# A change to a kernel

A Trainium2 kernel in Tile. Each change is traced through the code before it is run; then its result is given, and at the end why.

## The inputs

From the reference program:

~~~python
D_MODEL = 1024
BATCH = 1
SEQ = 2048
DEPTH = 1
GRID_W = 64
D_MIX = D_MODEL
D_ATT = D_MIX // 2
D_HG = D_MIX - D_ATT
ATT_HEADS = 8
ATT_HEAD_DIM = D_ATT // ATT_HEADS
HG_HEADS = 4
HG_HEAD_DIM = D_HG // HG_HEADS
WIN_ROWS_MAX = 8
WIN_COLS = 16
Q_BLOCK_W = 16
K_BLOCK_W = 32
HG_CHUNK = 64
IN_WIDTHS = (D_ATT, D_ATT, D_ATT, D_ATT, D_HG, D_HG, D_HG, D_HG, D_HG)
D_IN = sum(IN_WIDTHS)
LN_EPS = 1e-5
RMS_EPS = 1e-6
DEEPNORM_ALPHA = (2.0 * DEPTH) ** 0.25
DEEPNORM_BETA = (8.0 * DEPTH) ** -0.25
kernel_name = "hymba_natten_hgrn2_deepnorm_encoder"
_first_inputs = setup_inputs
_narrow_inputs = setup_inputs
~~~

The reference program's inputs, by name, type and shape:

~~~text
x: float32 [1, 2048, 1024]
w_in: float32 [1, 1024, 4608]
b_in: float32 [1, 4608]
rpb: float32 [1, 8, 15, 31]
lb_fwd_logits: float32 [2, 512]
lb_bwd_logits: float32 [2, 512]
hg_norm_gain: float32 [1, 512]
w_out: float32 [1, 1024, 1024]
b_out: float32 [1, 1024]
ln_gain: float32 [1, 1024]
ln_bias: float32 [1, 1024]
~~~

## The kernel

This version passes the check below. Parts that the changes do not touch are left out, as marked.

~~~python
from contextlib import ExitStack
import numpy as np
import concourse.bacc as _bacc
import concourse.bass as bass
import concourse.tile as tile
from concourse import mybir
from concourse.bass_utils import run_bass_kernel_spmd
from concourse.masks import make_identity
F32 = mybir.dt.float32
F32R = mybir.dt.float32r
I32 = mybir.dt.int32
U8 = mybir.dt.uint8
AF = mybir.ActivationFunctionType
ALU = mybir.AluOpType
P = 128
T = 2048
D = 1024
ROWS, COLS = 32, 64
TB = 512
NTB = T // TB
KT = D // P
ATT_HEADS, DH = 8, 64
HG_HEADS = 4
NCHUNK = 36
LEVELS = (1, 2, 4, 8, 16, 32, 64)
HC = 64
BUFS = dict(
    ST=3, PP=1, PX=1, ks=1, vt=2, km=3, qm=3, A=2, kt=2, ub=3, op=4, AH=1, dec=6, Sf=4, Sb=5, ms=2,
    hgry=2, hgra=2, sums=3, rs=3, mx=4, nm=4, stats=4, mv=2, va=2, nmr=2, lny=2, lna=2)
NEWTON = dict(hgr=16, ln=2)
V_TAGS = ("kt", "kt", "vt", "vt", "A", "A", "ks")
ALPHA = 2.0 ** 0.25
LN_EPS = 1e-5
RMS_EPS = 1e-6
NEG = -1e30
WIN_C0 = (0, 8, 24, 40)
WIN_W = (24, 32, 32, 24)
GROUP_RC = ((0, 1, 2), (1, 2, 3, 4), (3, 4, 5, 6), (5, 6, 7))
GROUP_VAR = (0, 1, 1, 2)
# ... lines 40 to 57 left out
def _build():
    nc = _bacc.Bacc("TRN2", target_bir_lowering=False, num_devices=1)
    def din(name, shape):
        return nc.dram_tensor("in_%s_dram" % name, shape, F32, kind="ExternalInput").ap()
    x_in = din("x", (T, D))
    xT_in = din("xT", (KT, P, T))
    w_in = din("w_in", (NCHUNK, P, KT, P))
    b_in = din("b_in", (P, NCHUNK))
    bias_in = din("rpb", (4, 3, 4, P, 2, 512))
    lb_in = din("lb", (P, 2, 2, HG_HEADS))
    gain_in = din("gain", (P, HG_HEADS))
    wo_in = din("w_out", (KT, P, D))
    vec_in = din("vecs", (3, P, D))
    out = nc.dram_tensor("out_0_dram", (T, D), F32, kind="ExternalOutput").ap()
    with tile.TileContext(nc) as tc, ExitStack() as top:
        cp = top.enter_context(tc.tile_pool(name="consts", bufs=1))
        xwp = top.enter_context(tc.tile_pool(name="xw", bufs=16))
        wp = top.enter_context(tc.tile_pool(name="w", bufs=2))
        rawp = top.enter_context(tc.tile_pool(name="raw", bufs=5))
        hp = top.enter_context(tc.tile_pool(name="h", bufs=18))
        pp = top.enter_context(tc.tile_pool(name="psum", bufs=2, space=bass.MemoryType.PSUM))
        wkp = top.enter_context(tc.tile_pool(name="wk", bufs=1))
        dr = top.enter_context(tc.tile_pool(name="dram", bufs=1, space=bass.MemoryType.DRAM))
        def ps_tile(tag, name):
            return pp.tile([P, 512], F32, tag=tag, name=name, bufs={"pj": 2, "lv": 2, "ms": 4}[tag])
        def wk(tag, shape, dtype=F32):
            return wkp.tile(shape, dtype, tag=tag, name=tag, bufs=BUFS[tag])
        def h_tile(name):
            return hp.tile([P, TB], F32, tag="h", name=name)
        ident = cp.tile([P, P], F32, name="ident")
        b_sb = cp.tile([P, NCHUNK], F32, name="b_sb")
        bs_sb = cp.tile([P, NCHUNK], F32, name="bs_sb")
        gain_sb = cp.tile([P, HG_HEADS], F32, name="gain_sb")
        def first_consts():
            make_identity(nc, ident)
            nc.sync.dma_start(out=b_sb, in_=b_in)
            nc.vector.tensor_scalar(out=bs_sb, in0=b_sb, scalar1=0.5, scalar2=None, op0=ALU.mult)
            nc.vector.tensor_scalar(out=b_sb[:, 0:4], in0=b_sb[:, 0:4], scalar1=0.125, scalar2=None, op0=ALU.mult)
            nc.sync.dma_start(out=gain_sb, in_=gain_in)
        issued = [None]
        def in_order(i):
            if issued[0] is not None:
                tc.add_manual_dep(i.ins, issued[0].ins.name, mybir.DependencyInfo(mybir.DependencyClass.NoSync, mybir.DependencyReason.DATA), reason="order")
            issued[0] = i
        def mm(out, lhsT, rhs, start, stop, **kw):
            in_order(nc.tensor.matmul(out, lhsT=lhsT, rhs=rhs, start=start, stop=stop, **kw))
        def transpose(out, in_):
            in_order(nc.tensor.transpose(out=out, in_=in_, identity=ident))
        last_split = [None]
        def after_x(i):
            tc.add_manual_dep(i.ins, last_split[0].ins.name, mybir.DependencyInfo(mybir.DependencyClass.NoSync, mybir.DependencyReason.DATA), reason="order")
        def split(dst, raw, scale=None):
            hi, lo = dst[:, 0], dst[:, 1]
            if scale is None:
                nc.scalar.copy(out=hi, in_=raw)
                last_split[0] = nc.vector.tensor_tensor(out=lo, in0=raw, in1=hi.bitcast(F32), op=ALU.subtract)
            else:
                nc.scalar.activation(hi, raw, AF.Copy, scale=scale)
                nc.vector.scalar_tensor_tensor(out=lo, in0=raw, scalar=scale, in1=hi.bitcast(F32), op0=ALU.mult, op1=ALU.subtract)
        def load_x(tb):
            tiles = []
            for kt in range(KT):
                raw = rawp.tile([P, TB], F32, tag="raw", name="xraw")
                nc.sync.dma_start(out=raw, in_=xT_in[kt, :, tb * TB:(tb + 1) * TB])
                t = xwp.tile([P, 2, TB], F32R, tag="xw", name="xt")
                split(t, raw)
                tiles.append(t)
            return tiles
        def first_loads():
            w = wp.tile([P, 2, KT, P], F32R, tag="w", name="wt")
            wraw = [rawp.tile([P, KT // 2, P], F32, tag="raw", name="wraw") for _ in range(2)]
            tiles = []
            for kt in range(KT):
                if kt % 2 == 0:
                    i, o = kt // 4, kt % 4
                    part = wraw[i][:, o:o + 2]
                    nc.sync.dma_start(out=part, in_=w_in[16, :, kt:kt + 2])
                    nc.vector.tensor_copy(out=w[:, 0, kt:kt + 2], in_=part)
                    nc.vector.tensor_tensor(out=w[:, 1, kt:kt + 2], in0=part, in1=w[:, 0, kt:kt + 2].bitcast(F32), op=ALU.subtract)
                raw = rawp.tile([P, TB], F32, tag="raw", name="xraw")
                (nc.scalar if kt < FIRST else nc.sync).dma_start(out=raw, in_=xT_in[kt, :, 0:TB])
                t = xwp.tile([P, 2, TB], F32R, tag="xw", name="xt")
                split(t, raw)
                tiles.append(t)
            return w, tiles
        FIRST = 0
        def load_w(c):
            w = wp.tile([P, 2, KT, P], F32R, tag="w", name="wt")
            for i in range(2):
                raw = rawp.tile([P, KT // 2, P], F32, tag="raw", name="wraw")
                nc.sync.dma_start(out=raw, in_=w_in[c, :, i * 4:i * 4 + 4])
                split(w[:, :, i * 4:i * 4 + 4], raw, 0.125 if c < 4 else None)
            return w
        def nat(ap):
            return ap.rearrange("p (r c) -> p r c", c=COLS)
        def evac_plain(ps, c, view=None):
            t = h_tile("hp")
            if view is None:
                nc.scalar.activation(t, ps, AF.Identity, bias=b_sb[:, c:c + 1])
            elif view == "q":
                nc.scalar.activation(t.rearrange("p (c r) -> p r c", r=8), nat(ps), AF.Identity, bias=b_sb[:, c:c + 1])
            else:
                nc.scalar.activation(
                    t.rearrange("p (a c r) -> p a r c", a=2, r=4),
                    ps.rearrange("p (a r c) -> p a r c", a=2, r=4),
                    AF.Identity, bias=b_sb[:, c:c + 1])
            return t
        def evac_tanh(ps, c):
            t = h_tile("ht")
            nc.scalar.activation(t, ps, AF.Tanh, bias=bs_sb[:, c:c + 1], scale=0.5)
            return t
        def evac_silu(ps, c):
            t = evac_tanh(ps, c)
            u = h_tile("hu")
            nc.scalar.activation(u, ps, AF.Identity, bias=bs_sb[:, c:c + 1], scale=0.5)
            nc.vector.scalar_tensor_tensor(out=u, in0=t, scalar=1.0, in1=u, op0=ALU.add, op1=ALU.mult)
            return u
        def spill(t, name):
            d = dr.tile([P, t.shape[1]], F32, name=name)
            nc.gpsimd.dma_start(out=d, in_=t)
            return d
        def newton_rsqrt(x, n, name):
            y = wk(name + "y", [P, NEWTON[name]])[:, 0:n]
            a = wk(name + "a", [P, NEWTON[name]])[:, 0:n]
            nc.vector.tensor_scalar(out=a.bitcast(I32), in0=x.bitcast(I32), scalar1=1, scalar2=None, op0=ALU.logical_shift_right)
            nc.vector.tensor_scalar(out=y.bitcast(I32), in0=a.bitcast(I32), scalar1=-1.0, scalar2=float(0x5F3759DF), op0=ALU.mult, op1=ALU.add)
            for _ in range(3):
                nc.vector.tensor_tensor(out=a, in0=y, in1=y, op=ALU.mult)
                nc.vector.scalar_tensor_tensor(out=a, in0=a, scalar=-0.5, in1=x, op0=ALU.mult, op1=ALU.mult)
                nc.vector.scalar_tensor_tensor(out=y, in0=a, scalar=1.5, in1=y, op0=ALU.add, op1=ALU.mult)
            return y
        cat = [[dr.tile([P, TB], F32, name="cat%d_%d" % (k, b)) for b in range(NTB)] for k in range(KT)]
        units = [("hg", u) for u in range(4)] + [("att", u) for u in range(4)]
        todo = [(half, kind, u) for half in range(2) for kind, u in units]
        xts = {}
        def unit_cols(kind, u):
            if kind == "hg":
                return [("q", 16 + u), ("zf", 20 + u), ("zb", 24 + u), ("v", 28 + u), ("g", 32 + u)]
            return [("q", u), ("k", 4 + u), ("v", 8 + u), ("g", 12 + u)]
        def project_unit(n, got):
            half, kind, u = todo[n]
            cols = unit_cols(kind, u)
            tbs = (0, 1) if half == 0 else (2, 3)
            if n == len(todo) - 1:
                jobs = [(col, tb) for tb in tbs for col in cols]
            else:
                jobs = [(col, tb) for col in cols for tb in tbs]
                if n in (0, 8):
                    jobs[1], jobs[2] = jobs[2], jobs[1]
                if n == 7:
                    jobs[-3], jobs[-2] = jobs[-2], jobs[-3]
            ws = {}
            if n == 0:
                ws[16], xts[0] = first_loads()
                first_consts()
            def key(job):
                (_, c), tb = job
                return (c, tb) if n == len(todo) - 1 else c
            for m, job in enumerate(jobs):
                for job2 in jobs[m:m + 2]:
                    if key(job2) not in ws:
                        ws[key(job2)] = load_w(job2[0][1])
                    if job2[1] not in xts:
                        xts[job2[1]] = load_x(job2[1])
                (what, c), tb = job
                w, xt = ws[key(job)], xts[tb]
                ps = ps_tile("pj", "pj")
                for kt in range(KT):
                    for i, (a, b) in enumerate(((0, 0), (0, 1), (1, 0))):
                        mm(ps, w[:, a, kt], xt[kt][:, b], kt == 0 and i == 0, kt == KT - 1 and i == 2)
                        if not (kt == KT - 1 and i == 2):
                            yield 1
                if what in ("zf", "zb"):
                    got[what, tb] = evac_tanh(ps, c)
                elif what == "g":
                    got[what, tb] = evac_silu(ps, c)
                elif kind == "hg":
                    got[what, tb] = evac_plain(ps, c)
                else:
                    got[what, tb] = evac_plain(ps, c, what)
                yield 1
        def mix(t, left, right, B, lo, n):
            a = t[:, left, lo:lo + n]
            ap = [list(a.ap[0]), [2 * B, n // (2 * B)], [(right - left) * TB + B, 2], [1, B]]
            return bass.AP(tensor=a.tensor, offset=a.offset, ap=ap)
        class HG:
            pass
        def hg_phase1(u, tb, h, st):
            q, tf, tbk, vT = h["q", tb], h["zf", tb], h["zb", tb], h["v", tb]
            ST = wk("ST", [P, 4, TB], F32)
            PP = wk("PP", [P, 2, TB], F32)
            PX = wk("PX", [P, 2, TB], F32)
# ... lines 250 to 252 left out
            ks = wk("ks", [P, TB], F32)
            nc.vector.tensor_tensor(out=ks, in0=ST[:, 0], in1=ST[:, 3], op=ALU.add)
            pv = ps_tile("ms", "pv")
            for c in range(4):
                transpose(pv[:, c * P:(c + 1) * P], vT[:, c * P:(c + 1) * P])
            vt = wk("vt", [P, 4, P], F32)
            nc.scalar.copy(out=vt.rearrange("p a b -> p (a b)"), in_=pv)
            yield 1
            AH = wk("AH", [P, 4, HC], F32)
            pd = ps_tile("lv", "pdiag")[:, 0:4 * HC].rearrange("p (c t) -> p c t", c=4)
# ... lines 263 to 272 left out
            for l, B in enumerate(LEVELS):
# ... lines 274 to 284 left out
                else:
                    A = wk("A", [P, 4, P], F32)
# ... lines 287 to 310 left out
                pk = ps_tile("ms", "pk")
# ... lines 312 to 317 left out
            pu = ps_tile("ms", "pu").rearrange("p (c t) -> p c t", c=4)
            for c in range(4):
                mm(pu[:, c], kts[0][:, c], vt[:, c], True, True)
            pub = ps_tile("ms", "pub").rearrange("p (c t) -> p c t", c=4)
# ... lines 322 to 326 left out
            po = ps_tile("ms", "po").rearrange("p (c t) -> p c t", c=4)
            S = st.Sf
            for c in range(4):
                mm(po[:, c], A[:, c], vt[:, c], c == 0, S is None and c == 0, skip_group_check=True)
            for c in range(4):
# ... lines 332 to 338 left out
                S = Sn
# ... lines 340 to 344 left out
        def hg_back(tb, r, st, ms):
            op, ub, Qg = r["op"], r["ub"], r["Qg"]
            S = st.Sb
            hi = 4 if S is not None else 3
            pb = ps_tile("ms", "pb").rearrange("p (c t) -> p c t", c=4)
            for c in (3, 2, 1, 0):
                if S is not None:
# ... lines 352 to 354 left out
                    S = Sn
                else:
                    S = ub[:, c]
# ... lines 358 to 362 left out
        def hg_norm(rs, ms):
            nc.vector.tensor_scalar(out=ms, in0=ms, scalar1=1.0 / P, scalar2=RMS_EPS, op0=ALU.mult, op1=ALU.add)
            inv = newton_rsqrt(ms.rearrange("p b c -> p (b c)"), 4 * NTB, "hgr")
            for tb in (3, 2, 1, 0):
                op = rs[tb]["op"]
                nc.vector.tensor_tensor(out=op, in0=op, in1=inv[:, 4 * tb:4 * tb + 4].unsqueeze(2).to_broadcast([P, 4, P]), op=ALU.mult)
        def hg_gate(u, tb, r):
            pt = ps_tile("ms", "pt")
            for c in range(4):
                transpose(pt[:, c * P:(c + 1) * P], r["op"][:, c])
            nc.vector.scalar_tensor_tensor(out=r["g"], in0=pt, scalar=gain_sb[:, u:u + 1], in1=r["g"], op0=ALU.mult, op1=ALU.mult)
            nc.gpsimd.dma_start(out=cat[4 + u][tb], in_=r["g"])
        hg_saved = {}
        deferred = []
        def hg_unit(half, u, h, ahead):
            st = HG()
            st.Sb = None
            if half == 0:
                st.Sf = None
                for tb in (0, 1):
                    r = yield from hg_phase1(u, tb, h, st)
                    dk = cp.tile([P, 2, 4], F32, name="dk%d_%d" % (u, tb))
# ... lines 385 to 421 left out
        TAIL = 5
        HG_WEIGHT = {0: 24, 1: 24 + 4}
        att_saved = {}
        def att_unit(half, u, h, ahead, by_group):
            if half == 0:
                rc0, nrc, groups = 0, 3, (0,)
                srcs = {}
                att_saved[u] = dict(
                    q=spill(h["q", 1], "sq%d" % u),
                    k1=spill(h["k", 1], "sk%d" % u), v1=spill(h["v", 1], "sv%d" % u),
                    k0=spill(h["k", 0][:, 256:512], "sk0%d" % u), v0=spill(h["v", 0][:, 256:512], "sv0%d" % u))
            else:
# ... lines 434 to 436 left out
                def reload(n):
                    t = h_tile("r" + n)
                    nc.sync.dma_start(out=t, in_=s[n])
                    h[n, 1] = t
                reload("q")
                for n in ("k", "v"):
                    t0 = h_tile("r0" + n)
                    nc.sync.dma_start(out=t0[:, 0:256], in_=s[n + "0"])
                    t1 = h_tile("r1" + n)
                    nc.sync.dma_start(out=t1, in_=s[n + "1"])
                    srcs[n, 1] = t0[:, 0:256]
                    h[n, 1] = t1
# ... lines 449 to 451 left out
            KL = wk("ST", [P, 7, 256], F32R)
            QS, ready = {}, set()
            V = {}
            def prep_q(g):
                q = h["q", g]
                QA = wk("km", [P, TB], F32R)
                QB = wk("qm", [P, TB], F32R)
                nc.scalar.copy(out=QA[A], in_=q[A])
                nc.scalar.copy(out=QB[Bh], in_=q[Bh])
                nc.vector.tensor_tensor(out=QA[Bh], in0=q[A], in1=QA[A].bitcast(F32), op=ALU.subtract)
                nc.vector.tensor_tensor(out=QB[A], in0=q[Bh], in1=QB[Bh].bitcast(F32), op=ALU.subtract)
                QS[g] = (QA, QB)
            def part(n, rc):
                if (n, rc) in srcs:
                    return srcs[n, rc]
                return h[n, rc // 2][:, (rc % 2) * 256:(rc % 2) * 256 + 256]
            def prep_k(rc):
                i = rc - rc0
                k = part("k", rc)
                nc.scalar.copy(out=K1A[A, i], in_=k[A])
                nc.scalar.copy(out=K1B[Bh, i], in_=k[Bh])
                nc.vector.tensor_tensor(out=KL[A, i], in0=k[A], in1=K1A[A, i].bitcast(F32), op=ALU.subtract)
                nc.vector.tensor_tensor(out=KL[Bh, i], in0=k[Bh], in1=K1B[Bh, i].bitcast(F32), op=ALU.subtract)
            def prep_v(rc):
                i = rc - rc0
                v = part("v", rc)
                V[i] = wk(V_TAGS[i], [P, 4, P])
                pv = ps_tile("ms", "pvw").rearrange("p (j e) -> p j e", j=4)
                for j in range(4):
                    n = 4 * WIN_W[j]
                    transpose(pv[0:n, j], v[:, 4 * WIN_C0[j]:4 * WIN_C0[j] + n])
                nc.scalar.copy(out=V[i][:, 1:3], in_=pv[:, 1:3])
                nc.scalar.copy(out=V[i][0:96, 0:4:3], in_=pv[0:96, 0:4:3])
            items = [(j, g) for g in groups for j in range(4)] if by_group else [(j, g) for j in range(4) for g in groups]
            state = {}
            table = [None, None, 0]
# ... lines 488 to 515 left out
            def turn(j, g):
                nch, n = len(GROUP_RC[g]), 4 * WIN_W[j]
                PTs = []
                for hd in range(2):
                    sb = state[j, g][hd]
                    pt = ps_tile("ms", "ptr")
                    for ch in range(nch):
                        transpose(pt[0:n, ch * P:(ch + 1) * P], sb[:, ch * n:(ch + 1) * n])
                    PT = wk("op", [P, 4, P])
                    nc.scalar.copy(out=PT[0:n, 0:nch].rearrange("p a b -> p (a b)"), in_=pt[0:n, 0:nch * P])
                    PTs.append(PT)
                state[j, g] = PTs
            def weigh(j, g):
                nch, n, i0 = len(GROUP_RC[g]), 4 * WIN_W[j], GROUP_RC[g][0] - rc0
                PTs = state.pop((j, g))
                po = ps_tile("ms", "pov")
                for ch in range(nch):
                    for hd, hh in ((0, A), (1, Bh)):
                        mm(po[hh, 0:P], V[i0 + ch][0:n, j, hh], PTs[hd][0:n, ch], ch == 0, ch == nch - 1)
                nc.vector.tensor_tensor(
                    out=nat(h["g", g])[:, :, 16 * j:16 * j + 16].rearrange("p r c -> p c r"), in0=po[:, 0:P].rearrange("p (c r) -> p c r", r=8),
                    in1=nat(h["g", g])[:, :, 16 * j:16 * j + 16].rearrange("p r c -> p c r"), op=ALU.mult)
                if j == 3:
                    nc.gpsimd.dma_start(out=cat[u][g], in_=h["g", g])
            def prep(g):
                if g not in QS:
                    prep_q(g)
                    new = []
                    for rc in GROUP_RC[g]:
                        if rc not in ready:
                            ready.add(rc)
                            prep_k(rc)
                            new.append(rc - rc0)
                    nc.sync.dma_start(out=K1A[Bh, new[0]:new[-1] + 1].bitcast(F32), in_=K1A[A, new[0]:new[-1] + 1].bitcast(F32))
                    nc.sync.dma_start(out=K1B[A, new[0]:new[-1] + 1].bitcast(F32), in_=K1B[Bh, new[0]:new[-1] + 1].bitcast(F32))
            def main():
# ... lines 552 to 556 left out
                for i in range(len(items) + 2):
                    if i < len(items):
                        prep(items[i][1])
                        scores(*items[i])
                        for rc in GROUP_RC[items[i][1]]:
                            if rc not in placed:
                                placed.add(rc)
                                yield 1
                                prep_v(rc)
                    if ahead is not None and i >= len(items) - 1:
                        ahead()
                    yield 1
# ... lines 569 to 573 left out
                    yield 1
            return (lambda: prep(groups[0])), main
        ATT_WEIGHT = {0: 3 + 3 * 6, 1: 7 + 3 * 14}
        def gate_consts():
            lb_sb = cp.tile([P, 2, 2, HG_HEADS], F32, name="lb_sb")
            nc.sync.dma_start(out=lb_sb, in_=lb_in)
            lbm = cp.tile([P, 2, HG_HEADS], F32, name="lbm")
            after_x(nc.vector.tensor_tensor(out=lbm, in0=lb_sb[:, :, 0], in1=lb_sb[:, :, 1], op=ALU.max))
            lbe = cp.tile([P, 2, 2, HG_HEADS], F32, name="lbe")
            for l in range(2):
                nc.vector.tensor_tensor(out=lbe[:, :, l], in0=lb_sb[:, :, l], in1=lbm, op=ALU.subtract)
            nc.scalar.activation(lbe, lbe, AF.Exp)
            nc.vector.tensor_tensor(out=lbm, in0=lbe[:, :, 0], in1=lbe[:, :, 1], op=ALU.add)
            nc.vector.reciprocal(out=lbm, in_=lbm)
            nc.vector.tensor_tensor(out=lbm, in0=lbe[:, :, 0], in1=lbm, op=ALU.mult)
            fb = cp.tile([P, 2, HG_HEADS], F32, name="fb")
            nc.vector.tensor_scalar(out=fb, in0=lbm, scalar1=-0.5, scalar2=0.5, op0=ALU.mult, op1=ALU.add)
            fa = cp.tile([P, 2, HG_HEADS], F32, name="fa")
            nc.vector.tensor_scalar(out=fa, in0=lbm, scalar1=0.5, scalar2=0.5, op0=ALU.mult, op1=ALU.add)
            fn = cp.tile([P, 2, HG_HEADS], F32, name="fn")
            nc.vector.tensor_scalar(out=fn, in0=fb, scalar1=-1.0, scalar2=None, op0=ALU.mult)
            masks = cp.tile([P, len(LEVELS) - 1, HC], U8, name="masks")
            idh = cp.tile([P, HC], F32, name="idh")
            pi = wk("mx", [P, 1], I32)
            fi = wk("kt", [P, HC], I32)
            nc.gpsimd.iota(pi, pattern=[[0, 1]], base=0, channel_multiplier=1)
            nc.gpsimd.iota(fi, pattern=[[1, HC]], base=0, channel_multiplier=0)
            after_x(nc.vector.tensor_scalar(out=pi, in0=pi, scalar1=HC - 1, scalar2=None, op0=ALU.bitwise_and))
            after_x(nc.vector.tensor_scalar(out=fi, in0=fi, scalar1=HC - 1, scalar2=None, op0=ALU.bitwise_and))
            eqs = wk("vt", [P, len(LEVELS), HC])
            for l in range(len(LEVELS)):
                sh = wk("A", [P, HC], I32)
                nc.vector.tensor_scalar(out=sh, in0=fi, scalar1=l, scalar2=None, op0=ALU.logical_shift_right)
                sp_ = wk("nm", [P, 1], I32)
                nc.vector.tensor_scalar(out=sp_, in0=pi, scalar1=l, scalar2=None, op0=ALU.logical_shift_right)
                shf = wk("op", [P, HC])
                nc.vector.tensor_copy(out=shf, in_=sh)
                pf = wk("mx", [P, 1])
                nc.vector.tensor_copy(out=pf, in_=sp_)
                nc.vector.tensor_scalar(out=eqs[:, l], in0=shf, scalar1=pf, scalar2=None, op0=ALU.is_equal)
            nc.vector.tensor_copy(out=idh, in_=eqs[:, 0])
            for l in range(len(LEVELS) - 1):
                nc.vector.tensor_tensor(out=masks[:, l], in0=eqs[:, l + 1], in1=eqs[:, l], op=ALU.subtract)
            return masks, idh, fa, fb, fn
        LEAD = 24
        gots = [{} for _ in todo]
        sizes = [2 * len(unit_cols(kind, u)) * 3 * KT for _, kind, u in todo]
        ends = np.cumsum(sizes)
        def all_fillers():
            for n in range(len(todo)):
                yield from project_unit(n, gots[n])
            yield from out_first()
        wo = {}
        first_half = []
        def load_wo(dh):
            for kt in range(KT):
                raw = rawp.tile([P, 512], F32, tag="raw", name="woraw")
                nc.sync.dma_start(out=raw, in_=wo_in[kt, :, dh * 512:(dh + 1) * 512])
                t = xwp.tile([P, 2, 512], F32R, tag="xw", name="wo")
                split(t, raw)
                wo[kt, dh] = t
        def out_first():
            load_wo(0)
            ct = load_cat(0)
            first_half.append(ct)
            for tt in range(4):
                ps = ps_tile("pj", "yp0")
                for kt in range(KT):
                    for i, (a, b) in enumerate(((0, 0), (0, 1), (1, 0))):
                        mm(ps, ct[kt][a][:, tt * P:(tt + 1) * P], wo[kt, 0][:, b], kt == 0 and i == 0, kt == KT - 1 and i == 2)
                        if not (kt == KT - 1 and i == 2):
                            yield 1
                y = h_tile("yh")
                nc.scalar.copy(out=y, in_=ps)
                first_half.append(y)
                yield 1
        def load_cat(tb, tags=None):
            ct = []
            for kt in range(KT):
                raw = rawp.tile([P, TB], F32, tag="raw", name="craw")
                nc.sync.dma_start(out=raw, in_=cat[kt][tb])
                hi = hp.tile([P, TB], F32R, tag="h", name="chi")
# ... lines 656 to 658 left out
                else:
                    if kt % 4 == 0:
                        lo4 = wp.tile([P, 4, TB], F32R, tag="w", name="clo")
# ... lines 662 to 666 left out
        pos = 0
        def advance(to):
            nonlocal pos
            while pos + 1 <= to:
                if next(fill, None) is None:
                    break
                pos += 1
# ... lines 674 to 677 left out
        def begin(n):
            half, kind, u = todo[n]
            ahead = None
            if n + 1 < len(todo) and todo[n + 1][1] == "att":
                def ahead():
                    need = [(w, 2 * todo[n + 1][0] + i) for w in "qkv" for i in range(2 if n + 2 < len(todo) else 1)]
                    if n + 1 in begun or any(k not in gots[n + 1] for k in need):
                        return
                    begin(n + 1)
            if kind == "hg":
                begun[n] = hg_unit(half, u, gots[n], ahead)
                return
            early, main = att_unit(half, u, gots[n], ahead, n == len(todo) - 1)
            begun[n] = main()
            early()
        for n, (half, kind, u) in enumerate(todo):
# ... lines 694 to 699 left out
            if n + 2 < len(todo):
                end = ends[n + 1] + LEAD
            elif n + 2 == len(todo):
                end = ends[n] + 96 + LEAD
            else:
                end = ends[n] + 96
            seen = 0.0
# ... lines 707 to 719 left out
        CLO = ("km", "qm", "ub", "op", "kt", "vt", "A", "op")
# ... lines 721 to 724 left out
        def load_pair(k):
            if (k // 2) % 2 == 0:
                t = wk("ST", [P, 2, D])
            else:
                t = wp.tile([P, 2, D], F32, tag="w", name="xpair")
            pairs[k] = t
            nc.sync.dma_start(out=t, in_=x_in[k * 2 * P:(k + 1) * 2 * P, :].rearrange("(a p) d -> p a d", p=P))
            for a in range(2):
                nc.vector.scalar_tensor_tensor(out=t[:, a], in0=t[:, a], scalar=ALPHA, in1=vec01[:, 0], op0=ALU.mult, op1=ALU.add)
# ... lines 734 to 736 left out
        nc.sync.dma_start(out=vec2, in_=vec_in[2])
        def normalise(rs):
            n = len(rs)
            last = rs[-1][1] == T - P
# ... lines 741 to 760 left out
        for tb in range(NTB):
# ... lines 762 to 765 left out
            for tt in range(4):
# ... lines 767 to 779 left out
                        ps = ps_tile("pj", "yp")[:, 0:c1 - c0]
# ... lines 781 to 789 left out
                stats = stats[:, 0:D // (cuts[-1] - cuts[-2])]
                waiting.append((r, r0, stats))
                if len(waiting) == 2 or (tb == NTB - 1 and tt >= 2):
                    normalise(waiting)
                    waiting = []
    return nc
def kernel(x, w_in, b_in, rpb, lb_fwd_logits, lb_bwd_logits, hg_norm_gain, w_out, b_out, ln_gain, ln_bias):
    x = np.asarray(x)
    w_in, b_in, rpb = np.asarray(w_in), np.asarray(b_in), np.asarray(rpb)
# ... lines 799 to 802 left out
    bias = np.full((4, 3, 4, P, 2, 512), NEG, np.float32)
    for (var, j), (dr, dc, ok) in _bias_index().items():
# ... lines 805 to 807 left out
    arrays = {
        "x": x2,
        "xT": np.ascontiguousarray(x2.T).reshape(KT, P, T),
        "w_in": np.ascontiguousarray(w_in[0].reshape(KT, P, NCHUNK, P).transpose(2, 1, 0, 3)),
        "b_in": np.ascontiguousarray(b_in[0].reshape(NCHUNK, P).T),
        "rpb": bias,
        "lb": np.ascontiguousarray(lb.reshape(2, 2, HG_HEADS, P).transpose(3, 0, 1, 2)),
        "gain": np.ascontiguousarray(np.asarray(hg_norm_gain)[0].reshape(HG_HEADS, P).T),
# ... lines 816 to 822 left out
~~~

## The check

Each version is built for the chip and then run in the instruction-level simulator with its race detector on. The run must end, and the outputs must be finite and agree with the reference within bounds. A version can fail by a data race, a semaphore race, a deadlock, NaN or inf, wrong values, a read of memory that it has not written, or a refusal by the build. The simulator fills memory that was never written with NaN and refuses most reads of bytes that still belong to an earlier tile. Tile gives a tile its slot at its first write; tiles of one tag take their slots in the order in which the code first writes them, while other ready work may be reordered; a deadlock over slots is found when the kernel is built.

## Change 1, to the kernel above

~~~diff
--- before.py
+++ after.py
@@ -26,9 +26,11 @@
 HC = 64
 BUFS = dict(
     ST=3, PP=1, PX=1, ks=1, vt=2, km=3, qm=3, A=2, kt=2, ub=3, op=4, AH=1, dec=6, Sf=4, Sb=5, ms=2,
-    hgry=2, hgra=2, sums=3, rs=3, mx=4, nm=4, stats=4, mv=2, va=2, nmr=2, lny=2, lna=2)
+    hgry=2, hgra=2, sums=3, rs=3, mx=4, nm=4, stats=4, mv=2, va=2, nmr=2, bvg=2, lny=2, lna=2)
 NEWTON = dict(hgr=16, ln=2)
+HB = 17
 V_TAGS = ("kt", "kt", "vt", "vt", "A", "A", "ks")
+V_COLS = ((28, 32), (29, 33), (30, 34), (31, 35), (8, 9), (10, 11))
 ALPHA = 2.0 ** 0.25
 LN_EPS = 1e-5
 RMS_EPS = 1e-6
@@ -63,6 +65,8 @@
     xT_in = din("xT", (KT, P, T))
     w_in = din("w_in", (NCHUNK, P, KT, P))
     b_in = din("b_in", (P, NCHUNK))
+    wv_in = din("w_v", (6, 4, P, 2, 2 * P))
+    bvg_in = din("b_vg", (HG_HEADS, P, 2 * P))
     bias_in = din("rpb", (4, 3, 4, P, 2, 512))
     lb_in = din("lb", (P, 2, 2, HG_HEADS))
     gain_in = din("gain", (P, HG_HEADS))
@@ -74,7 +78,7 @@
         xwp = top.enter_context(tc.tile_pool(name="xw", bufs=16))
         wp = top.enter_context(tc.tile_pool(name="w", bufs=2))
         rawp = top.enter_context(tc.tile_pool(name="raw", bufs=5))
-        hp = top.enter_context(tc.tile_pool(name="h", bufs=18))
+        hp = top.enter_context(tc.tile_pool(name="h", bufs=HB))
         pp = top.enter_context(tc.tile_pool(name="psum", bufs=2, space=bass.MemoryType.PSUM))
         wkp = top.enter_context(tc.tile_pool(name="wk", bufs=1))
         dr = top.enter_context(tc.tile_pool(name="dram", bufs=1, space=bass.MemoryType.DRAM))
@@ -94,6 +98,7 @@
             nc.vector.tensor_scalar(out=bs_sb, in0=b_sb, scalar1=0.5, scalar2=None, op0=ALU.mult)
             nc.vector.tensor_scalar(out=b_sb[:, 0:4], in0=b_sb[:, 0:4], scalar1=0.125, scalar2=None, op0=ALU.mult)
             nc.sync.dma_start(out=gain_sb, in_=gain_in)
+            nc.vector.tensor_scalar(out=gain_sb, in0=gain_sb, scalar1=0.5, scalar2=None, op0=ALU.mult)
         issued = [None]
         def in_order(i):
             if issued[0] is not None:
@@ -148,6 +153,18 @@
                 nc.sync.dma_start(out=raw, in_=w_in[c, :, i * 4:i * 4 + 4])
                 split(w[:, :, i * 4:i * 4 + 4], raw, 0.125 if c < 4 else None)
             return w
+        def fetch_v(idx, i):
+            raws = []
+            for o in range(2):
+                raw = rawp.tile([P, 2, 2 * P], F32, tag="raw", name="vraw")
+                nc.sync.dma_start(out=raw, in_=wv_in[idx, 2 * i + o])
+                raws.append(raw)
+            return raws
+        def place_v(raws):
+            w = wp.tile([P, 2, KT // 2, 2 * P], F32R, tag="w", name="wv")
+            for o, raw in enumerate(raws):
+                split(w[:, :, 2 * o:2 * o + 2], raw)
+            return w
         def nat(ap):
             return ap.rearrange("p (r c) -> p r c", c=COLS)
         def evac_plain(ps, c, view=None):
@@ -190,51 +207,116 @@
         units = [("hg", u) for u in range(4)] + [("att", u) for u in range(4)]
         todo = [(half, kind, u) for half in range(2) for kind, u in units]
         xts = {}
-        def unit_cols(kind, u):
+        def unit_jobs(n):
+            half, kind, u = todo[n]
+            tbs = (0, 1) if half == 0 else (2, 3)
             if kind == "hg":
-                return [("q", 16 + u), ("zf", 20 + u), ("zb", 24 + u), ("v", 28 + u), ("g", 32 + u)]
-            return [("q", u), ("k", 4 + u), ("v", 8 + u), ("g", 12 + u)]
-        def project_unit(n, got):
-            half, kind, u = todo[n]
-            cols = unit_cols(kind, u)
-            tbs = (0, 1) if half == 0 else (2, 3)
+                cols = [("q", 16 + u), ("zf", 20 + u), ("zb", 24 + u), ("vg", u)]
+            elif u % 2 == 0:
+                cols = [("q", u), ("k", 4 + u), ("v2", 4 + u // 2), ("g", 12 + u)]
+            else:
+                cols = [("q", u), ("k", 4 + u), ("g", 12 + u)]
             if n == len(todo) - 1:
-                jobs = [(col, tb) for tb in tbs for col in cols]
-            else:
-                jobs = [(col, tb) for col in cols for tb in tbs]
-                if n in (0, 8):
-                    jobs[1], jobs[2] = jobs[2], jobs[1]
-                if n == 7:
-                    jobs[-3], jobs[-2] = jobs[-2], jobs[-3]
-            ws = {}
-            if n == 0:
-                ws[16], xts[0] = first_loads()
-                first_consts()
-            def key(job):
-                (_, c), tb = job
-                return (c, tb) if n == len(todo) - 1 else c
+                return [(n, what, c, tb, (n, what, tb)) for tb in tbs for what, c in cols]
+            jobs = [(n, what, c, tb, (n, what)) for what, c in cols for tb in tbs]
+            if n in (0, 8):
+                jobs[1], jobs[2] = jobs[2], jobs[1]
+            if n == 7:
+                jobs[-3], jobs[-2] = jobs[-2], jobs[-3]
+            return jobs
+        PAIRED = ("vg", "v2")
+        def job_size(job):
+            return 48 if job[1] in PAIRED else 24
+        vtok = {(p, rc): dr.tile([4 * COLS, 2 * P], F32, name="vt%d_%d" % (p, rc)) for p in range(2) for rc in range(8)}
+        def projections():
+            jobs = [job for n in range(len(todo)) for job in unit_jobs(n)]
+            ws, raws = {}, {}
+            def prepare(job):
+                n, what, c, tb, key = job
+                if tb not in xts:
+                    xts[tb] = load_x(tb)
+                if key in ws:
+                    return
+                if what in PAIRED:
+                    ws[key] = [place_v(fetch_v(c, 0))]
+                    if what == "vg":
+                        bias = wk("bvg", [P, 2 * P])
+                        nc.sync.dma_start(out=bias, in_=bvg_in[c])
+                        ws[key].append(bias)
+                    raws[key] = fetch_v(c, 1)
+                else:
+                    ws[key] = load_w(c)
+            ws[0, "q"], xts[0] = first_loads()
+            first_consts()
             for m, job in enumerate(jobs):
-                for job2 in jobs[m:m + 2]:
-                    if key(job2) not in ws:
-                        ws[key(job2)] = load_w(job2[0][1])
-                    if job2[1] not in xts:
-                        xts[job2[1]] = load_x(job2[1])
-                (what, c), tb = job
-                w, xt = ws[key(job)], xts[tb]
-                ps = ps_tile("pj", "pj")
-                for kt in range(KT):
-                    for i, (a, b) in enumerate(((0, 0), (0, 1), (1, 0))):
-                        mm(ps, w[:, a, kt], xt[kt][:, b], kt == 0 and i == 0, kt == KT - 1 and i == 2)
-                        if not (kt == KT - 1 and i == 2):
-                            yield 1
-                if what in ("zf", "zb"):
-                    got[what, tb] = evac_tanh(ps, c)
-                elif what == "g":
-                    got[what, tb] = evac_silu(ps, c)
-                elif kind == "hg":
-                    got[what, tb] = evac_plain(ps, c)
-                else:
-                    got[what, tb] = evac_plain(ps, c, what)
+                n, what, c, tb, key = job
+                got = gots[n]
+                after = jobs[m + 1:m + 2]
+                prepare(job)
+                xt = xts[tb]
+                if what not in PAIRED:
+                    for job2 in after:
+                        prepare(job2)
+                    w = ws[key]
+                    ps = ps_tile("pj", "pj")
+                    for kt in range(KT):
+                        for i, (a, b) in enumerate(((0, 0), (0, 1), (1, 0))):
+                            mm(ps, w[:, a, kt], xt[kt][:, b], kt == 0 and i == 0, kt == KT - 1 and i == 2)
+                            if not (kt == KT - 1 and i == 2):
+                                yield 1
+                    if what in ("zf", "zb"):
+                        got[what, tb] = evac_tanh(ps, c)
+                    elif what == "g":
+                        got[what, tb] = evac_silu(ps, c)
+                    elif todo[n][1] == "hg":
+                        got[what, tb] = evac_plain(ps, c)
+                    else:
+                        got[what, tb] = evac_plain(ps, c, what)
+                    yield 1
+                    continue
+                if key in raws:
+                    ws[key].insert(1, place_v(raws.pop(key)))
+                if what == "vg":
+                    bias = ws[key][2].unsqueeze(1)
+                    v = h_tile("hv").rearrange("p (c e) -> p c e", c=4)
+                    g = h_tile("hg").rearrange("p (c e) -> p c e", c=4)
+                banks = [ps_tile("pj", "pv"), ps_tile("pj", "pv")]
+                for i in range(2):
+                    for bank in range(2):
+                        ps = banks[bank]
+                        for t in range(2):
+                            tok = (2 * bank + t) * P
+                            for kt in range(KT // 2):
+                                for o, (a, b) in enumerate(((0, 0), (0, 1), (1, 0))):
+                                    last = i == 1 and kt == KT // 2 - 1 and o == 2
+                                    mm(ps[:, t * 2 * P:(t + 1) * 2 * P], xt[4 * i + kt][:, b, tok:tok + P], ws[key][i][:, a, kt],
+                                       i == 0 and t == 0 and kt == 0 and o == 0, last, skip_group_check=True)
+                                    if (kt * 3 + o) % 2 and not (last and t == 1):
+                                        yield 1
+                        if i == 1:
+                            pe = ps.rearrange("p (t h e) -> p t h e", t=2, h=2)
+                            if what == "vg":
+                                for dst, o in ((v, 0), (g, 1)):
+                                    nc.vector.tensor_tensor(
+                                        out=dst[:, 2 * bank:2 * bank + 2], in0=pe[:, :, o],
+                                        in1=bias[:, :, o * P:(o + 1) * P].to_broadcast([P, 2, P]), op=ALU.add)
+                            else:
+                                st = h_tile("hv2").rearrange("p (i e) -> p i e", i=2)
+                                nc.scalar.copy(out=st.rearrange("p i e -> p (i e)"), in_=ps)
+                                to = vtok[c - 4, 2 * tb + bank].rearrange("(c i r) e -> r c i e", i=2, r=2)
+                                for r in range(2):
+                                    nc.gpsimd.dma_start(out=to[r], in_=st[r * COLS:(r + 1) * COLS])
+                            if bank == 0:
+                                yield 1
+                    if i == 0 and after and after[0][4] != key:
+                        for job2 in after:
+                            prepare(job2)
+                if what == "vg":
+                    t = h_tile("ht")
+                    g = g.rearrange("p c e -> p (c e)")
+                    nc.scalar.activation(t, g, AF.Tanh, scale=0.5)
+                    nc.vector.scalar_tensor_tensor(out=g, in0=t, scalar=1.0, in1=g, op0=ALU.add, op1=ALU.mult)
+                    got["v", tb], got["g", tb] = v, g
                 yield 1
         def mix(t, left, right, B, lo, n):
             a = t[:, left, lo:lo + n]
@@ -243,7 +325,7 @@
         class HG:
             pass
         def hg_phase1(u, tb, h, st):
-            q, tf, tbk, vT = h["q", tb], h["zf", tb], h["zb", tb], h["v", tb]
+            q, tf, tbk, vt = h["q", tb], h["zf", tb], h["zb", tb], h["v", tb]
             ST = wk("ST", [P, 4, TB], F32)
             PP = wk("PP", [P, 2, TB], F32)
             PX = wk("PX", [P, 2, TB], F32)
@@ -252,11 +334,6 @@
                 nc.scalar.activation(ST[:, 3 * d], t, AF.Identity, bias=fb[:, d, u:u + 1], scale=fn[:, d, u:u + 1])
             ks = wk("ks", [P, TB], F32)
             nc.vector.tensor_tensor(out=ks, in0=ST[:, 0], in1=ST[:, 3], op=ALU.add)
-            pv = ps_tile("ms", "pv")
-            for c in range(4):
-                transpose(pv[:, c * P:(c + 1) * P], vT[:, c * P:(c + 1) * P])
-            vt = wk("vt", [P, 4, P], F32)
-            nc.scalar.copy(out=vt.rearrange("p a b -> p (a b)"), in_=pv)
             yield 1
             AH = wk("AH", [P, 4, HC], F32)
             pd = ps_tile("lv", "pdiag")[:, 0:4 * HC].rearrange("p (c t) -> p c t", c=4)
@@ -364,13 +441,14 @@
             nc.vector.tensor_scalar(out=ms, in0=ms, scalar1=1.0 / P, scalar2=RMS_EPS, op0=ALU.mult, op1=ALU.add)
             inv = newton_rsqrt(ms.rearrange("p b c -> p (b c)"), 4 * NTB, "hgr")
             for tb in (3, 2, 1, 0):
-                op = rs[tb]["op"]
-                nc.vector.tensor_tensor(out=op, in0=op, in1=inv[:, 4 * tb:4 * tb + 4].unsqueeze(2).to_broadcast([P, 4, P]), op=ALU.mult)
+                op, g = rs[tb]["op"], rs[tb]["g"]
+                for c in range(4):
+                    nc.vector.scalar_tensor_tensor(out=op[:, c], in0=op[:, c], scalar=inv[:, 4 * tb + c:4 * tb + c + 1], in1=g[:, c * P:(c + 1) * P], op0=ALU.mult, op1=ALU.mult)
         def hg_gate(u, tb, r):
             pt = ps_tile("ms", "pt")
             for c in range(4):
                 transpose(pt[:, c * P:(c + 1) * P], r["op"][:, c])
-            nc.vector.scalar_tensor_tensor(out=r["g"], in0=pt, scalar=gain_sb[:, u:u + 1], in1=r["g"], op0=ALU.mult, op1=ALU.mult)
+            nc.scalar.activation(r["g"], pt, AF.Copy, scale=gain_sb[:, u:u + 1])
             nc.gpsimd.dma_start(out=cat[4 + u][tb], in_=r["g"])
         hg_saved = {}
         deferred = []
@@ -428,8 +506,8 @@
                 srcs = {}
                 att_saved[u] = dict(
                     q=spill(h["q", 1], "sq%d" % u),
-                    k1=spill(h["k", 1], "sk%d" % u), v1=spill(h["v", 1], "sv%d" % u),
-                    k0=spill(h["k", 0][:, 256:512], "sk0%d" % u), v0=spill(h["v", 0][:, 256:512], "sv0%d" % u))
+                    k1=spill(h["k", 1], "sk%d" % u),
+                    k0=spill(h["k", 0][:, 256:512], "sk0%d" % u))
             else:
                 rc0, nrc, groups = 1, 7, (1, 2, 3)
                 srcs = {}
@@ -439,13 +517,12 @@
                     nc.sync.dma_start(out=t, in_=s[n])
                     h[n, 1] = t
                 reload("q")
-                for n in ("k", "v"):
-                    t0 = h_tile("r0" + n)
-                    nc.sync.dma_start(out=t0[:, 0:256], in_=s[n + "0"])
-                    t1 = h_tile("r1" + n)
-                    nc.sync.dma_start(out=t1, in_=s[n + "1"])
-                    srcs[n, 1] = t0[:, 0:256]
-                    h[n, 1] = t1
+                t0 = h_tile("r0k")
+                nc.sync.dma_start(out=t0[:, 0:256], in_=s["k0"])
+                t1 = h_tile("r1k")
+                nc.sync.dma_start(out=t1, in_=s["k1"])
+                srcs["k", 1] = t0[:, 0:256]
+                h["k", 1] = t1
             A, Bh = slice(0, 64), slice(64, 128)
             K1A = wk("ST", [P, 7, 256], F32R)
             K1B = wk("ST", [P, 7, 256], F32R)
@@ -472,16 +549,15 @@
                 nc.scalar.copy(out=K1B[Bh, i], in_=k[Bh])
                 nc.vector.tensor_tensor(out=KL[A, i], in0=k[A], in1=K1A[A, i].bitcast(F32), op=ALU.subtract)
                 nc.vector.tensor_tensor(out=KL[Bh, i], in0=k[Bh], in1=K1B[Bh, i].bitcast(F32), op=ALU.subtract)
-            def prep_v(rc):
+            def load_v(rc):
                 i = rc - rc0
-                v = part("v", rc)
                 V[i] = wk(V_TAGS[i], [P, 4, P])
-                pv = ps_tile("ms", "pvw").rearrange("p (j e) -> p j e", j=4)
-                for j in range(4):
-                    n = 4 * WIN_W[j]
-                    transpose(pv[0:n, j], v[:, 4 * WIN_C0[j]:4 * WIN_C0[j] + n])
-                nc.scalar.copy(out=V[i][:, 1:3], in_=pv[:, 1:3])
-                nc.scalar.copy(out=V[i][0:96, 0:4:3], in_=pv[0:96, 0:4:3])
+                src = vtok[u // 2, rc]
+                e0 = (u % 2) * P
+                for j0, step, n, dc in ((1, 1, P, WIN_C0[2] - WIN_C0[1]), (0, 3, 4 * WIN_W[0], WIN_C0[3] - WIN_C0[0])):
+                    a = src[4 * WIN_C0[j0]:4 * WIN_C0[j0] + n, e0:e0 + P]
+                    ap = bass.AP(tensor=a.tensor, offset=a.offset, ap=[list(a.ap[0]), [dc * 4 * a.ap[0][0], 2], list(a.ap[-1])])
+                    nc.sync.dma_start(out=V[i][0:n, j0:j0 + step + 1:step], in_=ap)
             items = [(j, g) for g in groups for j in range(4)] if by_group else [(j, g) for j in range(4) for g in groups]
             state = {}
             table = [None, None, 0]
@@ -532,9 +608,9 @@
                 for ch in range(nch):
                     for hd, hh in ((0, A), (1, Bh)):
                         mm(po[hh, 0:P], V[i0 + ch][0:n, j, hh], PTs[hd][0:n, ch], ch == 0, ch == nch - 1)
-                nc.vector.tensor_tensor(
-                    out=nat(h["g", g])[:, :, 16 * j:16 * j + 16].rearrange("p r c -> p c r"), in0=po[:, 0:P].rearrange("p (c r) -> p c r", r=8),
-                    in1=nat(h["g", g])[:, :, 16 * j:16 * j + 16].rearrange("p r c -> p c r"), op=ALU.mult)
+                nc.vector.scalar_tensor_tensor(
+                    out=nat(h["g", g])[:, :, 16 * j:16 * j + 16].rearrange("p r c -> p c r"), in0=po[:, 0:P].rearrange("p (c r) -> p c r", r=8), scalar=b_sb[:, 8 + u:9 + u],
+                    in1=nat(h["g", g])[:, :, 16 * j:16 * j + 16].rearrange("p r c -> p c r"), op0=ALU.add, op1=ALU.mult)
                 if j == 3:
                     nc.gpsimd.dma_start(out=cat[u][g], in_=h["g", g])
             def prep(g):
@@ -561,8 +637,7 @@
                         for rc in GROUP_RC[items[i][1]]:
                             if rc not in placed:
                                 placed.add(rc)
-                                yield 1
-                                prep_v(rc)
+                                load_v(rc)
                     if ahead is not None and i >= len(items) - 1:
                         ahead()
                     yield 1
@@ -573,7 +648,7 @@
                         weigh(*items[i - 2])
                     yield 1
             return (lambda: prep(groups[0])), main
-        ATT_WEIGHT = {0: 3 + 3 * 6, 1: 7 + 3 * 14}
+        ATT_WEIGHT = {0: 3 * 6, 1: 3 * 14}
         def gate_consts():
             lb_sb = cp.tile([P, 2, 2, HG_HEADS], F32, name="lb_sb")
             nc.sync.dma_start(out=lb_sb, in_=lb_in)
@@ -615,13 +690,12 @@
             for l in range(len(LEVELS) - 1):
                 nc.vector.tensor_tensor(out=masks[:, l], in0=eqs[:, l + 1], in1=eqs[:, l], op=ALU.subtract)
             return masks, idh, fa, fb, fn
-        LEAD = 24
+        LEAD, EXTRA = 24, 48
         gots = [{} for _ in todo]
-        sizes = [2 * len(unit_cols(kind, u)) * 3 * KT for _, kind, u in todo]
+        sizes = [sum(job_size(job) for job in unit_jobs(n)) for n in range(len(todo))]
         ends = np.cumsum(sizes)
         def all_fillers():
-            for n in range(len(todo)):
-                yield from project_unit(n, gots[n])
+            yield from projections()
             yield from out_first()
         wo = {}
         first_half = []
@@ -680,7 +754,7 @@
             ahead = None
             if n + 1 < len(todo) and todo[n + 1][1] == "att":
                 def ahead():
-                    need = [(w, 2 * todo[n + 1][0] + i) for w in "qkv" for i in range(2 if n + 2 < len(todo) else 1)]
+                    need = [(w, 2 * todo[n + 1][0] + i) for w in "qk" for i in range(2 if n + 2 < len(todo) else 1)]
                     if n + 1 in begun or any(k not in gots[n + 1] for k in need):
                         return
                     begin(n + 1)
@@ -698,9 +772,9 @@
                 weight += TAIL
             start = pos
             if n + 2 < len(todo):
-                end = ends[n + 1] + LEAD
+                end = ends[n + 1] + LEAD + (EXTRA if kind == "att" and u % 2 == 0 else 0)
             elif n + 2 == len(todo):
-                end = ends[n] + 96 + LEAD
+                end = ends[n] + 72 + LEAD
             else:
                 end = ends[n] + 96
             seen = 0.0
@@ -809,6 +883,11 @@
         "x": x2,
         "xT": np.ascontiguousarray(x2.T).reshape(KT, P, T),
         "w_in": np.ascontiguousarray(w_in[0].reshape(KT, P, NCHUNK, P).transpose(2, 1, 0, 3)),
+        "w_v": np.stack([
+            w_in[0].reshape(KT // 2, 2, P, NCHUNK, P)[:, :, :, list(c)].transpose(0, 2, 1, 3, 4).reshape(KT // 2, P, 2, 2 * P)
+            for c in V_COLS]),
+        "b_vg": np.stack([
+            np.broadcast_to(b_in[0].reshape(NCHUNK, P)[list(c)].reshape(2 * P), (P, 2 * P)) for c in V_COLS[:HG_HEADS]]),
         "b_in": np.ascontiguousarray(b_in[0].reshape(NCHUNK, P).T),
         "rpb": bias,
         "lb": np.ascontiguousarray(lb.reshape(2, 2, HG_HEADS, P).transpose(3, 0, 1, 2)),
~~~

### Trace

1. Hunks in order.
 - BUFS gains `bvg=2`; `HB = 17` replaces 18 h slots; `V_COLS` is new.
 - Inputs `w_v` and `b_vg`.
 - `gain_sb` is halved in `first_consts`.
 - `fetch_v`/`place_v` use tags raw and w.
 - `unit_jobs`/`projections` replace `project_unit`; paired jobs take two pj banks; `vtok` is 16 DRAM tiles.
 - `hg_phase1` takes `vt` from an h tile and drops four transposes.
 - `hg_norm` multiplies by `g`; `hg_gate` becomes an activation.
 - Attention v spills and reloads go; `prep_v` becomes `load_v` by DMA.
 - `weigh` adds a bias.
 - Weights, `sizes`, `ahead`, `end` and host arrays follow.

2. Space. `bvg` adds 2 x 256 x 4 = 2048 bytes per partition; one h slot fewer gives back 512 x 4 = 2048. `wv` is 2*4*256*4 = 8192 bytes, as `wt`; `vraw` is 2048, as `wraw`. Net growth is zero.

3. Host data. `w_in[0].reshape(4, 2, P, 36, P)[:, :, :, list(c)]` is (4,2,P,2,P), transposed to (4,P,2,2,P), then (4,P,2,256). Entry 2i+o, inner k, is model row tile 4i+2o+k. `place_v` puts it at local index 2o+k, and the matmul pairs local kt with `xt[4 * i + kt]`. Columns (28+u, 32+u) and (8,9),(10,11) match the old v and g chunks. `b_vg` stacks to (4,P,256). All agree.

4. Paired matmul. `lhsT` is x [128,128 tokens], `rhs` is w [128,256], output is 128 partitions by 256 columns of one bank. Is the accumulation right with start only at i=0, t=0, kt=0, o=0? The Trainium skill's PSUM page says first_mm clears written bits over the whole bank in the written quadrants. So t=1's first matmul finds clear bits at columns 256-511 and overwrites; later ones add, i=1 included. Two banks use both pj slots. Bank 0 is evacuated while PE writes bank 1, a different bank. The next job's first pj write follows bank 0's release by already issued evacuations.

5. w slots (2). At zb tb1, prefetch places vg half 0 in the free slot and keeps two raw tiles of five. On entry, `ws[key].insert(1, place_v(raws.pop(key)))` takes zb's slot, whose matmuls have been issued. The list is [w0, w1, bias], so `ws[key][2]` is right. At tb0 the next key is equal, so nothing loads. At tb1, after i=0, `prepare` loads the next w into w0's slot, last read just before. At the following q tb1, zf takes w1's slot. For n=7 the swapped list is q0,q1,k0,g0,k1,g1: x(2) replaces x(0), last read by g0, and x(3) replaces x(1), last read by g1. No cycle appears.

6. Yield counts. Eight groups of 12 matmuls give 6 yields each, 48; the two `last and t==1` ones are dropped, then one after bank 0 and one at the end: 48 = `job_size`. An hg unit is 144+96 = 240; an even attention unit 240; an odd one 144. In n=14, `ends[14]+72+24` covers q,k,g of tb2 and q of tb3. In n=15, group 2 is prepared at i=4 and needs k of tb3, 24 yields further. About 12/42 of the 144 remaining yields is 41 if the unseen driver spreads them evenly, so it is there. `ATT_WEIGHT` drops exactly the 3 and 7 yields removed.

7. Could `load_v` read `vtok` before it is written in program order? `load_v` sits in `main`, which `begin` only creates; `early` touches q and k only. By iteration n, `pos` is past `ends[n]`, assuming the unseen driver reaches `end`. v2 runs in the even unit of the pair, before both users. Half 1's rc 1-3 come from half 0 and stay in uniquely named DRAM tiles.

8. `vtok` layout. Token partition is 64*r+c, i is the 128-token tile, so row is 2i+r and the destination index c*4+i*2+r. That matches the k view `(a c r)` with r=4. Both r and all c, i are written: 256 rows. Bank gives rc = 2*tb+bank.

9. `load_v`. Pair (1,2): start 8*4=32, second block 64 rows on, 128 rows, last row 223. Pair (0,3): start 0, second 160, 96 rows, last 255. Destinations `1:3` and `0:4:3` match. The multi-row step is on the DRAM side, so the SBUF partition rule is not involved. `weigh` reads only `0:n`, written. The hand-made AP keeps `a.tensor`, so Tile sees the DRAM dependency between the gpsimd writes and sync reads.

10. Values. Old hg gate: (tanh(z/2)+1)*z/2; now (tanh+1)*z, twice that, and `gain_sb` carries 0.5. `hg_norm` multiplies token-major op by token-major g, then `hg_gate` transposes and applies the per-feature gain. Same product. Attention bias moved after the weighted sum: equal if weights sum to 1. `weigh` never divides, so normalisation lies in `scores`, left out. `b_sb[:, 8 + u]` is not scaled by the q scaling (0:4) and its partitions match po's features.

11. Legality. The evacuation add has one PSUM input. `weigh` has PSUM, SBUF and an fp32 [P,1] scalar. The ScalarE page allows a per-partition pointer scale; SBUF output. `bias` as [P,1,128] broadcast to [P,2,128] matches `pe[:, :, o]`.

12. h slots: does 17 suffice when v lives until its last matmul instead of its transpose? At an hg start in half 0 there are the unit's 10 tiles plus 1 ahead. When tb0 ends, q, zf, zb and v go, with about 5 to 6 ahead tiles written. Attention units hold two v tiles fewer, and two v reloads disappear; EXTRA brings 6+3 ahead tiles, as the former 8+1. `hg_unit` is left out, so the exact peak cannot be formed, nor whether `r["g"]` is set before `hg_norm` there.

13. Weighing. No fault was found in printed lines. The riskiest new access is the `vtok` read, closed by the c,i,r layout and by `ends[n]` preceding `main`. What remains is the slot count in h, whose failure would be a build deadlock, and the order of `g` in unseen `hg_unit`. A pass is forecast.

Verdict before the run: it passes the check (chance of passing: 80 in 100).

### Result

The version passed the check.

## Why change 1 passed

A near version was refused by the build:

~~~text
ValueError: Not enough space for pool "wk" with 81.125 kb per partition, max_allocated=0 in MemoryType.SB. There was 79.875 kb per partition left
  Pool allocated at kernel.py:83
  line 873, in kernel: nc = _build()
  line 76, in _build: with tile.TileContext(nc) as tc, ExitStack() as top:
~~~

From that version to this one:

~~~diff
--- before.py
+++ after.py
@@ -29,5 +29,5 @@
     hgry=2, hgra=2, sums=3, rs=3, mx=4, nm=4, stats=4, mv=2, va=2, nmr=2, bvg=2, lny=2, lna=2)
 NEWTON = dict(hgr=16, ln=2)
-HB = 18
+HB = 17
 V_TAGS = ("kt", "kt", "vt", "vt", "A", "A", "ks")
 V_COLS = ((28, 32), (29, 33), (30, 34), (31, 35), (8, 9), (10, 11))
~~~

The tightest place is SBUF space for pool `wk`, opened last among the SBUF pools. The change adds tag `bvg=2`, filled by `bias = wk("bvg", [P, 2 * P])`: 256 fp32 values, 1024 bytes per slot, 2 KiB per partition for two slots.

The line that pays is `HB = 17`, used in `hp = top.enter_context(tc.tile_pool(name="h", bufs=HB))`. An `h` tile is `[P, TB]` fp32, 512 x 4 = 2 KiB per partition.

The near version differs only in `HB = 18`. Its message says `wk` needs 81.125 kb with 79.875 kb left, a shortfall of 1.25. One `h` slot fewer leaves 81.875, so the same `wk` fits with 0.75 to spare. Taking `bvg` off instead gives 79.125 against 79.875, the same 0.75, which matches the earlier kernel's fit with 18 `h` slots.

The rule is in the message: pools share each partition's bytes, and a pool larger than what is left is refused.

The smaller `h` pool had its own risk, a slot cycle. The pass shows that 17 slots build without one. The lines that fix the peak are partly in the left-out `hg_unit`, so the pass shows this, not a count on the page.

On a chip. No chip run of this version is shown, and a pass in the simulator leaves that open.

The trace in hindsight. The forecast was right. Step 2 decided the space question: 2048 bytes added by `bvg`, 2048 given back by one `h` slot, recounted and correct. It balanced the change without the pool totals, which only the near version's message supplies.

One sentence of step 7, repeated in step 13, is too broad: before iteration 15 the driver's target is `end = ends[n] + 72 + LEAD` with n=14, so `pos` is aimed 96 past `ends[14]`, short of `ends[15]`, which lies 144 past it. The conclusion stands, since the last unit reads `vtok` tiles whose `v2` jobs lie in unit 14 or in half 0, before `ends[14]`.

Step 12 could not form the `h` peak, since `hg_unit` is left out; the result settles that 17 slots do not deadlock at build. Step 6 assumed that the left-out driver lines spread the yields evenly, step 7 that they reach `end`, step 10 assumed normalisation in `scores`, and step 12 left open when `r["g"]` is set. The passing run settles these for the checker.

To carry over. When a change adds a buffer to a nearly full SBUF, set its bytes per partition times slots against what the same change gives back, and then check that the pool that lost a slot still covers its live tiles.
